# A change to a kernel

A Trainium2 kernel in Tile. Each change is traced through the code before it is run; then its result is given, and at the end why.

## The inputs

From the reference program:

~~~python
D_MODEL = 1024
BATCH = 1
SEQ = 512
DEPTH = 2
N_HEADS = 16
HEAD_DIM = D_MODEL // N_HEADS
D_FF = -(-8 * D_MODEL // (3 * 256)) * 256
N_A_LAYERS = DEPTH // 2
N_B_LAYERS = DEPTH - N_A_LAYERS
BLOCK = 128
ROPE_THETA = 10000.0
NORM_EPS = 1e-6
DILATED_BRANCHES = ((128, 1), (512, 4), (2048, 16))
DEPTH_2 = 1
HG_HEADS = 4
HG_KDIM = 128
HG_VDIM = 128
HG_KWIDTH = HG_HEADS * HG_KDIM
HG_WIDTH = HG_HEADS * HG_VDIM
DA_HEADS = 4
DA_HEAD_DIM = 64
DA_WIDTH = DA_HEADS * 2 * DA_HEAD_DIM
MIX_WIDTH = HG_WIDTH + DA_WIDTH
IN_SIZES = (HG_KWIDTH, HG_KWIDTH, HG_WIDTH, HG_WIDTH, DA_WIDTH, DA_WIDTH, DA_WIDTH)
IN_WIDTH = sum(IN_SIZES)
D_FF_2 = -(-8 * D_MODEL // (3 * 256)) * 256
CHUNK = 64
Q_BLOCK = 128
EPS = 1e-6
N_MOD = 6
_drawn_inputs = setup_inputs
def setup_inputs(seed=0):
    out = dict(first_inputs(seed))
    for name, value in second_inputs(seed + 1).items():
        if name != "x":
            out[name + "_2"] = value
    return out
def setup_inputs(seed=0):
    import zlib
    import numpy as np
    out = dict(_drawn_inputs(seed))
    spreads = {}
    factors = {'norm_mix': 3.272,
     'norm_kv': 8.0,
     'norm_ffn': 2.922,
     'norm_final': 2.708,
     'b_ada_2': 4.443,
     'norm1_w_2': 7.539,
     'hgrn_gnorm_w_2': 8.0,
     'diff_lambda_k1_2': 4.634,
     'diff_lambda_q2_2': 64.0,
     'diff_lambda_k2_2': 64.0,
     'diff_subln_w_2': 64.0,
     'norm2_w_2': 8.0,
     'final_norm_w_2': 7.678}
    for name, (base, spread) in spreads.items():
        noise = np.random.default_rng([zlib.crc32(name.encode()), seed]).standard_normal(out[name].shape)
        drawn = base * np.exp(spread * noise) if base else spread * noise
        out[name] = __import__('jax').numpy.asarray(drawn.astype(out[name].dtype))
    for name, factor in factors.items():
        out[name] = (out[name] * factor).astype(out[name].dtype)
    return out
~~~

## The kernel

This version passes the check below. Parts that the changes do not touch are left out, as marked.

~~~python
import math
from contextlib import ExitStack
import numpy as np
import concourse.bass as bass
import concourse.tile as tile
from concourse import mybir
from concourse._compat import with_exitstack
FT = mybir.dt.float32
FR = mybir.dt.float32r
U8 = mybir.dt.uint8
I32 = mybir.dt.int32
AF = mybir.ActivationFunctionType
OP = mybir.AluOpType
P = 128
T = 512
D = 1024
KT = 8
NTB = 4
FF = 2816
NF = FF // P
HALF = NF // 2
EPS = 1e-6
NEG = -1.0e30
UNIT = 16
LATE = 2
ORDER2 = (0, 1, 2, 3, 4, 5, 6, 7)
LAT = 0.2
RAWBUFS = 2
QKBUFS = 2
VEC = {}
# ... lines 31 to 36 left out
NVEC = _o
CST = {"tri": 0, "nones": 1, "mask0": 2, "ident": 3}
def weight_plan():
    tiles = []
    gains = {}
    def gain(name, width, i0):
        for hu in range(i0 // 8, len(tiles) // 8):
            gains[hu] = (name, width)
    def form_a(name, m_list, nk=KT, k0=0, c0=0):
        for m in m_list:
            for k in range(nk):
                tiles.append((name, (k0 + k) * P, c0 + m * P))
    def form_b(name, c0):
        for k in range(KT):
            for j in range(4):
                tiles.append((name, k * P, c0 + j * P))
    def pair_k(name, ca, cb):
        for k in range(KT):
            for c in (ca, cb):
                tiles.append((name, k * P, c))
    def out_proj(name, order):
        for ks in (order[:KT - LATE], order[KT - LATE:]):
            for m in range(KT):
                for k in ks:
                    tiles.append((name, k * P, m * P))
    def ffn(g, u, d):
        for half in range(2):
            for f in range(half * HALF, (half + 1) * HALF):
                form_a(g, [f])
                form_a(u, [f])
            form_a(d, range(8), nk=HALF, k0=half * HALF)
# ... lines 68 to 103 left out
PLAN, GAINS = weight_plan()
NTILES = len(PLAN)
NUNITS = -(-NTILES // UNIT)
class Core:
    def __init__(self, nc):
        self.nc = nc
        self.pe_t = 0.0
        self.act_t = 0.0
        self.dve_t = 0.0
        self.flags = {}
        self.free = list(range(8))
        self.held = []
        self.threads = []
    def mm(self, out, lhsT, rhs, start, stop, n=512, group=True):
        self.nc.tensor.matmul(out, lhsT, rhs, start=start, stop=stop, skip_group_check=not group)
        self.pe_t += n / 2400.0 * (4 if rhs.dtype == FT else 1) + 0.003
    def tr(self, out, in_, ident):
        self.nc.tensor.transpose(out, in_, ident)
        self.pe_t += 0.11
    def act(self, out, in_, func, n=512, **kw):
        self.nc.scalar.activation(out, in_, func, **kw)
        extra = sum(0.09 for k in ("scale", "bias", "accum_out") if k in kw and not isinstance(kw[k], float))
        self.act_t = max(self.act_t, self.pe_t) + n / 1200.0 + 0.06 + extra
        return self.act_t + LAT
    def _dve(self, n, rate):
        self.dve_t = max(self.dve_t, self.pe_t) + n / rate + 0.07
        return self.dve_t + LAT
    def tt(self, out, a, b, op, n=512):
        self.nc.vector.tensor_tensor(out, a, b, op)
        return self._dve(n, 960.0)
    def ts(self, out, a, s1, s2, op0, op1=None, n=512, fast=True):
        if op1 is None:
            self.nc.vector.tensor_scalar(out, a, s1, None, op0)
        else:
            self.nc.vector.tensor_scalar(out, a, s1, s2, op0, op1)
        return self._dve(n, 1920.0 if fast else 960.0)
    def stt(self, out, a, s, b, op0, op1, n=512):
        self.nc.vector.scalar_tensor_tensor(out, a, s, b, op0, op1)
        return self._dve(n, 960.0)
    def now(self):
        return self.pe_t + LAT
    def set(self, flag, t=0.0):
        self.flags[flag] = t
    def get(self, *flags):
        for f in flags:
            if f not in self.flags:
                yield f
        t = max(self.flags[f] for f in flags)
        if t > self.pe_t:
            yield t
    def alloc(self, n=1):
        if len(self.free) < n:
            yield lambda: len(self.free) >= n
        got, self.free = self.free[:n], self.free[n:]
        return got
    def reserve(self, banks):
        self.held = [b for b in banks if b not in self.free]
        self.free = [b for b in self.free if b not in banks]
    def release(self, banks):
        self.free += [b for b in banks if b not in self.held]
        self.held = [b for b in self.held if b not in banks]
    def spawn(self, gen, prio=10):
        th = [prio, len(self.threads), gen, None, 0.0]
        self.threads.append(th)
    def run(self, main):
        self.spawn(main, 1000)
        live = self.threads
        while live:
            ready = []
            for th in live:
                c = th[3]
                if c is None or (c in self.flags if isinstance(c, str) else c()):
                    ready.append(th)
            assert ready, ([(th[0], th[3]) for th in live], self.free)
            now = [th for th in ready if th[4] <= self.pe_t]
            if now:
                th = min(now, key=lambda q: (q[0], q[1]))
            else:
                th = min(ready, key=lambda q: q[4])
                self.pe_t = th[4]
# ... lines 184 to 189 left out
            if isinstance(r, (int, float)):
                th[4] = r
            else:
                th[3] = r
@with_exitstack
def kernel_body(ctx: ExitStack, tc, wst, wada, xT, vec, cst, rope, bias1, alibi, hmask, out):
    nc = tc.nc
    E = Core(nc)
    ctx.enter_context(tc.manual_schedule())
    persist = ctx.enter_context(tc.tile_pool(name="persist", bufs=1))
    wpool = ctx.enter_context(tc.tile_pool(name="wpool", bufs=3))
    tmp = ctx.enter_context(tc.tile_pool(name="tmp", bufs=2))
    psum = ctx.enter_context(tc.tile_pool(name="psum", bufs=1, space=bass.MemoryType.PSUM))
    ps = psum.tile([P, 8, 512], FT, name="ps")
    h = persist.tile([P, KT, T], FT, name="h")
    xh = persist.tile([P, KT, T], FR, name="xh")
    xl = persist.tile([P, KT, T], FR, name="xl")
    vt = persist.tile([P, NVEC], FT, name="vt")
    ident = persist.tile([P, P], FT, name="ident")
    cr = persist.tile([P, 4, P], FR, name="cr")
    ones = persist.tile([P, 1], FT, name="ones")
    mod = persist.tile([P, 48], FT, name="mod")
    sc = persist.tile([P, KT], FT, name="sc")
    acc = persist.tile([P, T], FT, name="acc")
    acc2 = persist.tile([P, T], FT, name="acc2")
    rb = persist.tile([P, T], FT, name="rb")
    rc = persist.tile([P, 4, NTB], FT, name="rc")
    gv = persist.tile([P, 64], FT, name="gv")
    def V(name, k=0, n=1):
        o, _ = VEC[name]
        return vt[:, o + k:o + k + n]
    def C(name):
        return cr[:, CST[name], :]
    raw, half_hi, half_lo = {}, {}, {}
    state = {"loaded": 0, "prepped": 0, "i": 0}
    NHALF = -(-NTILES // 8)
    def load_unit(split=1):
        u = state["loaded"]
        t = wpool.tile([P, UNIT * P], FT, name="wraw", bufs=RAWBUFS)
        n = min(UNIT, NTILES - u * UNIT) * P
        s = n // split
        for i in range(split):
            nc.sync.dma_start(t[:, i * s:(i + 1) * s], wst[u, :, i * s:(i + 1) * s])
        raw[u] = t
        state["loaded"] += 1
    def prep_half(split=1):
# ... lines 236 to 240 left out
        hi = wpool.tile([P, 1024], FR, name="whi")
        lo = wpool.tile([P, 1024], FR, name="wlo")
        g = GAINS.get(hu)
        if g is None:
            s = n // split
            for i in range(split):
                c = slice(i * s, (i + 1) * s)
                E.act(hi[:, c], src[:, c], AF.Copy, n=s)
                E.tt(lo[:, c], src[:, c], hi[:, c].bitcast(FT), OP.subtract, n=s)
        else:
            name, w = g
            for i in range(n // w):
                k = PLAN[t0 + i * (w // P)][1] // P
                c = slice(i * w, (i + 1) * w)
                E.act(hi[:, c], src[:, c], AF.Copy, scale=V(name, k), n=w)
                E.stt(lo[:, c], src[:, c], V(name, k), hi[:, c].bitcast(FT), OP.mult, OP.subtract, n=w)
        half_hi[hu], half_lo[hu] = hi, lo
        state["prepped"] += 1
    def wtile(i, n=1, look=2):
        hu = i // 8
        while state["prepped"] <= min(hu + look, NHALF - 1):
            while state["loaded"] <= min(state["prepped"] // 2 + RAWBUFS - 1, NUNITS - 1):
                load_unit()
            prep_half()
        o = (i % 8) * P
        return half_hi[hu][:, o:o + n * P], half_lo[hu][:, o:o + n * P]
    def take(n):
        i = state["i"]
        state["i"] += n
        return i
    def skip_to_unit():
        state["i"] = -(-state["i"] // UNIT) * UNIT
    def xs(k):
        return xh[:, k, :], xl[:, k, :]
    def mm3(o, w, x, first, last):
        E.mm(o, w[0], x[0], first, False)
        E.mm(o, w[0], x[1], False, False)
        E.mm(o, w[1], x[0], False, last)
    def gemm_a(bank, i0, x=xs, nk=KT, stride=1, look=2, hook=None, need=None):
        for k in range(nk):
            if need:
                yield from E.get(f"{need}{k}")
            mm3(ps[:, bank, :], wtile(i0 + k * stride, look=look), x(k), k == 0, k == nk - 1)
            if hook:
                hook(k)
            yield
    def gemm_b(banks, i0, hook=None, need=None):
        for k in range(KT):
            if hook:
                hook(k)
            if need:
                yield from E.get(f"{need}{k}")
            wh, wl = wtile(i0 + 4 * k, 4)
            for tb in range(NTB):
                o = ps[:, banks[tb], :]
                a, b = xh[:, k, tb * P:(tb + 1) * P], xl[:, k, tb * P:(tb + 1) * P]
                E.mm(o, a, wh, k == 0, False)
                E.mm(o, a, wl, False, False)
                E.mm(o, b, wh, False, k == KT - 1)
                yield
    def split_hi(k, gain=None):
        if gain is None:
            return E.act(xh[:, k, :], h[:, k, :], AF.Copy)
        return E.act(xh[:, k, :], h[:, k, :], AF.Copy, scale=V(gain, k))
    def split_lo(k, gain=None):
        if gain is None:
            return E.tt(xl[:, k, :], h[:, k, :], xh[:, k, :].bitcast(FT), OP.subtract)
        return E.stt(xl[:, k, :], h[:, k, :], V(gain, k), xh[:, k, :].bitcast(FT), OP.mult, OP.subtract)
    def square(a, k, gain=None):
        q = tmp.tile([P, T], FT, name="sq") if k else a
        if gain is None:
            return q, E.act(q, h[:, k, :], AF.Square)
        return q, E.act(q, h[:, k, :], AF.Square, scale=V(gain, k))
    def update(m, bank, tag, x=True, gain=None, scale=None, gain2=None, after=None):
        if scale is None:
            d = E.tt(h[:, m, :], ps[:, bank, :], h[:, m, :], OP.add)
        else:
            d = E.stt(h[:, m, :], ps[:, bank, :], scale(m), h[:, m, :], OP.mult, OP.add)
        E.release([bank])
        if tag is None:
            return
        yield d
        if x and after is None:
            d1 = split_hi(m, gain)
            yield d1
# ... lines 326 to 338 left out
        E.set(f"{tag}a{m}", d)
        if x and after is not None:
            yield from E.get(f"{after}{m}")
            d1 = split_hi(m, gain)
# ... lines 343 to 345 left out
    def col_sums(src, bank):
        for tb in range(NTB):
            E.mm(ps[:, bank, tb:tb + 1], src[:, tb * P:(tb + 1) * P], ones, True, True, n=16)
    def rsqrt_cols(dst, m):
        t = tmp.tile([P, 3, NTB], FT, name="rs")
        yield E.act(t[:, 0], m, AF.Ln, n=4)
        yield E.act(t[:, 1], t[:, 0], AF.Exp, scale=-0.5, n=4)
        E.tt(t[:, 2], t[:, 1], t[:, 1], OP.mult, n=4)
        E.tt(t[:, 2], t[:, 2], m, OP.mult, n=4)
        E.ts(t[:, 2], t[:, 2], -0.5, 1.5, OP.mult, OP.add, n=4)
        yield E.tt(dst, t[:, 1], t[:, 2], OP.mult, n=4)
    def rstd_cols(dst, src, bank, width):
        col_sums(src, bank)
        yield E.now()
        m = tmp.tile([P, NTB], FT, name="ms")
        yield E.ts(m, ps[:, bank, 0:NTB], 1.0 / width, EPS, OP.mult, OP.add, n=4)
        yield from rsqrt_cols(dst, m)
    def bcast(src, bank):
        for tb in range(NTB):
            E.tr(ps[:, bank, tb * P:(tb + 1) * P], src[:, tb:tb + 1].to_broadcast([P, P]), ident)
    def norm(tag, cols, banks=None, table=None, gate=None):
        yield from E.get(f"{tag}a{KT - 1}")
        if gate:
            yield from E.get(gate)
        b = banks or (yield from E.alloc())
        preload()
        yield from rstd_cols(rc[:, 0], acc, b[0], D)
# ... lines 373 to 376 left out
        yield E.now()
        E.set(f"{tag}rb", E.act(rb, ps[:, b[0], :], AF.Copy))
        if banks is None:
            E.release(b)
    LNEXP = "natural_log_exp_and_others"
    SILU = "silu_and_others"
    table = {"now": None}
    def preload(name=LNEXP):
        nc.scalar.preload_act_table_set(name)
        E.act_t += 1.3
    KEYS = (((1, 0), (3, 384)), ((2, 0),), ((0, 0),))
    QRYS = (((2, 0), (0, 384)), ((1, 0),), ((3, 0),))
    GW = (512, 256, 512)
    KPOS = {j: (g, c0) for g, bl in enumerate(KEYS) for j, c0 in bl}
    ZB = (0, 2, 4)
    PASSES = ((0, 0), (0, 1), (1, 0))
    def out_proj(tag, o, flags, xfree, upd, order=tuple(range(KT)), scale=None):
        def add_k(k):
            yield from E.get(flags[k])
            yield E.act(xh[:, k, :], o[:, k, :], AF.Copy)
            E.set(f"{tag}k{k}", E.tt(xl[:, k, :], o[:, k, :], xh[:, k, :].bitcast(FT), OP.subtract))
        def partial(m, b):
            yield E.now()
            if scale is None:
                E.tt(h[:, m, :], ps[:, b, :], h[:, m, :], OP.add)
            else:
                E.stt(h[:, m, :], ps[:, b, :], scale(m), h[:, m, :], OP.mult, OP.add)
            E.release([b])
        yield from E.get(xfree)
        for k in range(KT):
            E.spawn(add_k(k), 5)
        early, late = order[:KT - LATE], order[KT - LATE:]
        i = take(KT * KT)
        for m in range(KT):
            b = yield from E.alloc()
            for y, k in enumerate(early):
                yield from E.get(f"{tag}k{k}")
                mm3(ps[:, b[0], :], wtile(i + m * len(early) + y), xs(k), y == 0, k == early[-1])
                yield
            E.spawn(partial(m, b[0]), 3)
        i += KT * len(early)
        for m0 in range(0, KT, 4):
            banks = []
            for y, k in enumerate(late):
                yield from E.get(f"{tag}k{k}")
                for m in range(m0, m0 + 4):
                    if y == 0:
                        banks += yield from E.alloc()
                    mm3(ps[:, banks[m - m0], :], wtile(i + m * LATE + y), xs(k), y == 0, k == late[-1])
                    if k == late[-1]:
                        E.spawn(upd(m, banks[m - m0]), 3)
                    yield
            if m0:
                for k in range(KT):
                    E.set(f"{tag}r{k}", E.now())
    def ffn(tag, pool, explicit, upd, scale=None):
        ph = [pool.tile([P, T], FR, name=f"ph{i}") for i in range(HALF)]
        pl = [pool.tile([P, T], FR, name=f"pl{i}") for i in range(HALF)]
        def act_chain(half, f, bg, bu):
            if half:
                yield from E.get(f"{tag}d{f}")
            s = pool.tile([P, T], FT, name="fs", bufs=2)
            if explicit:
                yield E.act(s, ps[:, bg, :], AF.Silu)
                d = E.tt(s, ps[:, bu, :], s, OP.mult)
            else:
                yield from E.get(f"{tag}rb")
                g = pool.tile([P, T], FT, name="fg", bufs=2)
                u = pool.tile([P, T], FT, name="fu", bufs=2)
                d = E.tt(g, ps[:, bg, :], rb, OP.mult)
                E.tt(u, ps[:, bu, :], rb, OP.mult)
                yield d
                yield E.act(s, g, AF.Silu)
                d = E.tt(s, s, u, OP.mult)
            E.release([bg, bu])
            yield d
            yield E.act(ph[f], s, AF.Copy)
            E.set(f"{tag}p{half}_{f}", E.tt(pl[f], s, ph[f].bitcast(FT), OP.subtract))
        for half in range(2):
            for f in range(HALF):
                bg, bu = yield from E.alloc(2)
                first = half == 0 and f == 0
                yield from gemm_a(bg, take(KT), need=f"{tag}x" if first else None)
                yield from gemm_a(bu, take(KT))
                E.spawn(act_chain(half, f, bg, bu), 4)
            for m in range(KT):
                b = yield from E.alloc()
                hook = (lambda k: E.set(f"{tag}d{k}", E.now())) if m == KT - 1 else None
                yield from gemm_a(b[0], take(HALF), lambda k: (ph[k], pl[k]), nk=HALF,
                                  need=f"{tag}p{half}_" if m == 0 else None, hook=hook)
                E.spawn(upd(m, b[0], half), 3)
    nc.sync.dma_start(h[:, 0, :], xT[:, 0, :])
    load_unit(split=4)
    nc.sync.dma_start(vt, vec)
    nc.sync.dma_start(h[:, 1, :], xT[:, 1, :])
    craw = tmp.tile([P, 4, P], FT, name="craw", tag="sq")
    nc.sync.dma_start(craw, cst)
    nc.sync.dma_start(h[:, 2, :], xT[:, 2, :])
    load_unit()
    for k in range(3, KT):
        nc.sync.dma_start(h[:, k, :], xT[:, k, :])
    nc.vector.memset(ones, 1.0)
    preload()
    def make_vz(pool):
        vz = [pool.tile([P, NTB, 2, P], FR, name=f"vz{i}") for i in range(2)]
        for t in vz:
            nc.gpsimd.memset(t.bitcast(FT), 0.0)
        return vz
    def evac_v(tag, pool, p, bank, vz, keep=False):
        yield from E.get(f"{tag}0rb")
        f = pool.tile([P, T], FT, name="vT", bufs=2)
        d = E.tt(f, ps[:, bank, :], rb, OP.mult)
        E.release([] if keep else [bank])
        if keep:
            E.set("Az1_-1", d)
        yield d
        if p:
            yield from E.get(f"{tag}pv{p - 1}")
        b = yield from E.alloc()
        for j in range(NTB):
            E.tr(ps[:, b[0], j * P:(j + 1) * P], f[:, j * P:(j + 1) * P], ident)
        yield E.now()
        z = ps[:, b[0], :].rearrange("p (j hd e) -> p j hd e", j=NTB, hd=2)
        hi = [vz[0][:, :, hd, hd * 64:(hd + 1) * 64] for hd in range(2)]
        for hd in range(2):
            d = E.act(hi[hd], z[:, :, hd, :], AF.Copy, n=256)
        yield d
        for hd in range(2):
            d = E.tt(vz[1][:, :, hd, hd * 64:(hd + 1) * 64], z[:, :, hd, :], hi[hd].bitcast(FT), OP.subtract, n=256)
        E.release(b)
        E.set(f"{tag}v{p}", d)
    def gemm_two(banks, i0, hook=None, need=None):
        for k in range(KT):
            if hook:
                hook(k)
            if need:
                yield from E.get(f"{need}{k}")
            for y in range(2):
                mm3(ps[:, banks[y], :], wtile(i0 + 2 * k + y), xs(k), k == 0, k == KT - 1)
            yield
    def pv(tag, p, w, vz, o):
        b = yield from E.alloc()
        first = True
        for j in (1, 3, 2, 0):
            g, c0 = KPOS[j]
            yield from E.get(f"{tag}w{g}_{p}", f"{tag}v{p}")
            n = T - P * j
            for x, y in PASSES:
                for hd in range(2):
                    E.mm(ps[:, b[0], j * P:], vz[x][:, j, hd, :], w[g][y][:, hd, c0:c0 + n], first, True, n=n,
                         group=False)
                    first = False
        E.set(f"{tag}pv{p}", E.now())
        yield E.now()
        E.set(f"{tag}o{p}", E.act(o[:, p, :], ps[:, b[0], :], AF.Copy))
        E.release(b)
    def attention0(pool):
        o = pool.tile([P, KT, T], FT, name="o")
        vz = make_vz(pool)
        qk = {}
        def evac_qk(p, which, bank, scale, keep=False):
            yield from E.get("A0rb")
            f = pool.tile([P, T], FT, name="qkf", bufs=2)
            d = E.stt(f, ps[:, bank, :], scale, rb, OP.mult, OP.mult)
            E.release([] if keep else [bank])
            if keep:
                E.set("Az2_-1", d)
            yield d
            if p >= QKBUFS:
                yield from E.get(f"Aqk{p - QKBUFS}")
            hi = pool.tile([P, T], FR, name=which + "hi", bufs=QKBUFS)
            lo = pool.tile([P, T], FR, name=which + "lo", bufs=QKBUFS)
            qk[which, p] = (hi, lo)
            yield E.act(hi, f, AF.Copy)
            E.set(f"A{which}{p}", E.tt(lo, f, hi.bitcast(FT), OP.subtract))
        def first_hook(k):
            if k == 0:
                for kk in range(2):
                    split_hi(kk, "norm_mix0")
                    E.set(f"A0x{kk}", split_lo(kk, "norm_mix0"))
                nc.scalar.activation(cr, craw, AF.Copy)
                nc.vector.tensor_copy(ident, craw[:, 3, :])
            if k + 2 < KT:
                split_hi(k + 2, "norm_mix0")
                E.set(f"A0x{k + 2}", split_lo(k + 2, "norm_mix0"))
            q, d = square(acc, k)
            if k:
                d = E.tt(acc, acc, q, OP.add)
            E.set(f"A0a{k}", d)
        def pair(p):
# ... lines 567 to 569 left out
            def chain(g):
# ... lines 571 to 573 left out
                t = e[g] = pool.tile([P, 2, GW[g]], FT, name=f"e{g}")
# ... lines 575 to 580 left out
                hi = pool.tile([P, 2, GW[g]], FR, name=f"sph{g}")
                lo = pool.tile([P, 2, GW[g]], FR, name=f"spl{g}")
                sp[g] = (hi, lo)
                yield E.act(hi, t, AF.Copy, n=n)
                E.set(f"As{g}_{p}", E.tt(lo, t, hi.bitcast(FT), OP.subtract, n=n))
            def weights(g):
# ... lines 587 to 590 left out
                if last:
                    E.release((ZB[g], ZB[g] + 1))
                yield d
                if p:
                    yield from E.get(f"Apv{p - 1}")
                hi = pool.tile([P, 2, GW[g]], FR, name=("wh0", "wh1", "sph2")[g])
                lo = pool.tile([P, 2, GW[g]], FR, name=("wl0", "wl1", "spl2")[g])
                w[g] = (hi, lo)
                yield E.act(hi, e[g], AF.Copy, n=n)
                d = E.tt(lo, e[g], hi.bitcast(FT), OP.subtract, n=n)
                E.set(f"Ae{g}_{p}")
                E.set(f"Aw{g}_{p}", d)
            def suffix(j):
                g, c0 = KPOS[j]
                for hd in range(2):
                    for j2 in range(3, j - 1, -1):
                        g2, c2 = KPOS[j2]
                        n = T - P * j2
                        for i in range(2):
                            E.mm(ps[:, ZB[g] + hd, c0 + P * (j2 - j):c0 + T - P * j],
                                 C("tri") if j2 == j else C("nones"), sp[g2][i][:, hd, c2:c2 + n],
                                 False, True, n=n, group=False)
            yield from E.get(f"Aq{p}", f"Ak{p}")
            q, kk = qk["q", p], qk["k", p]
            for g, blocks in enumerate(KEYS):
                yield from E.get(f"Az{g}_{p - 1}")
                for a, b in PASSES:
                    for j, c0 in blocks:
                        for hd in range(2):
                            r = slice(hd * 64, hd * 64 + 64)
                            E.mm(ps[:, ZB[g] + hd, c0:c0 + T - P * j], kk[a][r, j * P:(j + 1) * P],
                                 q[b][r, j * P:], (a, b) == (0, 0) and c0 == 0, False, n=T - P * j, group=False)
                for j, c0 in blocks:
                    for hd in range(2):
                        E.mm(ps[:, ZB[g] + hd, c0:c0 + P], C("ident"), C("mask0"), False, True, n=P, group=False)
                E.spawn(chain(g), 10)
            E.set(f"Aqk{p}", E.now())
            yield from E.get(f"As0_{p}")
            suffix(3)
            yield from E.get(f"As1_{p}")
            suffix(1)
            E.spawn(weights(0), 10)
            suffix(2)
            E.spawn(weights(1), 10)
            yield from E.get(f"As2_{p}")
            suffix(0)
            for g in range(2):
                E.set(f"Asp{g}_{p}", E.now())
            E.spawn(weights(2), 10)
            yield from pv("A", p, w, vz, o)
            E.set(f"Asp2_{p}", E.now())
        state["i"] = 0
        prep_half(split=2)
        E.reserve(range(6))
        E.set("Az0_-1")
        E.spawn(norm("A0", "Arc", (4,)), 5)
        for p in range(8):
            if p == 0:
                b = yield from E.alloc(2)
                yield from gemm_two(b, take(2 * KT), hook=first_hook, need="A0x")
                E.spawn(evac_qk(p, "q", b[0], 0.125), 4)
                E.spawn(evac_qk(p, "k", b[1], 1.0), 4)
                E.spawn(pair(p), 10 + p)
            for which, scale in (("q", 0.125), ("k", 1.0))[:2 * (p > 0)]:
                if p >= QKBUFS:
                    yield from E.get(f"Aqk{p - QKBUFS}")
                early = (p, which) == (1, "q")
                b = (5,) if early else (yield from E.alloc())
                yield from gemm_a(b[0], take(KT))
                E.spawn(evac_qk(p, which, b[0], scale, early), 4)
                if which == "k":
                    E.spawn(pair(p), 10 + p)
            if p >= 2:
                yield from E.get(f"Av{p - 2}")
            b = (yield from E.alloc()) if p else (3,)
            yield from gemm_a(b[0], take(KT))
            E.spawn(evac_v("A", pool, p, b[0], vz, not p), 4)
        E.set("Ax", E.now())
        yield from out_proj("O0", o, [f"Ao{k}" for k in range(KT)], "Ax",
                            lambda m, b: update(m, b, "F0", gain="norm_ffn0", after="O0r"))
    def ada(pool):
        tiles = []
        def load():
            i = len(tiles)
            if i < 6 * KT:
                wt = pool.tile([P, D], FT, name="adaw", bufs=4)
                nc.sync.dma_start(wt, wada[i // KT, i % KT])
                tiles.append(wt)
        yield from E.get("F0rb")
        for _ in range(3):
            load()
        yield E.pe_t + 15.0
        yield E.act(sc, V("c", 0, KT), AF.Silu, n=8)
        for j in range(6):
            a = pool.tile([P, D], FT, name="adacc", bufs=2)
            for k in range(KT):
                i = j * KT + k
                if k == 0:
                    d = E.ts(a, tiles[i], sc[:, k:k + 1], None, OP.mult, n=D)
                else:
                    d = E.stt(a, tiles[i], sc[:, k:k + 1], a, OP.mult, OP.add, n=D)
                load()
                yield max(E.pe_t + 4.0, d)
            b = yield from E.alloc()
            for m in range(KT):
                E.mm(ps[:, b[0], m:m + 1], a[:, m * P:(m + 1) * P], ones, True, True, n=16)
            yield E.now()
            E.tt(mod[:, j * 8:j * 8 + 8], ps[:, b[0], 0:8], V("b_ada", j * 8, 8), OP.add, n=8)
            E.release(b)
        E.set("mod", E.now())
    X0 = (0, 4, 6)
    def softmax_rows(s, g, banks, bias, mx, den):
        d = 0.0
        c = X0[g]
        for i, c0 in QRYS[g]:
            n = P * (i + 1)
            for hd in range(2):
                nc.vector.tensor_tensor_reduce(s[:, hd, c0:c0 + n], ps[:, banks[hd], c0:c0 + n], bias[:, T - n:],
                                               1.0, 2 * NEG, OP.add, OP.max, mx[:, c:c + 1])
                d = E._dve(n + 20, 960.0)
                c += 1
        cs = slice(X0[g], c)
        yield E.ts(mx[:, cs], mx[:, cs], -1.0, None, OP.mult, n=4)
        c = X0[g]
        for i, c0 in QRYS[g]:
            n = P * (i + 1)
            for hd in range(2):
# ... lines 718 to 723 left out
    def attention1(pool):
        o = pool.tile([P, KT, T], FT, name="o")
        vz = make_vz(pool)
        bias = pool.tile([P, T], FT, name="bias")
        rp = pool.tile([P, 2, T], FT, name="rp")
        nc.sync.dma_start(bias, bias1)
        nc.sync.dma_start(rp, rope)
        qk = {}
        def evac_qk(p, which, bank, scale, x):
            yield from E.get("Brope")
            if x >= 2:
                yield from E.get(f"Bf{x - 2}")
            f = pool.tile([P, T], FT, name="rf", bufs=2)
            fs = pool.tile([P, T], FT, name="rfs", bufs=2)
            t1 = pool.tile([P, T], FT, name="rt", bufs=2)
            d = E.act(f, ps[:, bank, :], AF.Copy)
            for q4 in range(4):
                s4 = q4 ^ 1
                nc.sync.dma_start(fs[q4 * 32:(q4 + 1) * 32, :], f[s4 * 32:(s4 + 1) * 32, :])
            E.stt(t1, ps[:, bank, :], scale, rp[:, 0, :], OP.mult, OP.mult)
            E.release([bank])
            yield d + 2.4
            yield E.stt(fs, fs, scale, rp[:, 1, :], OP.mult, OP.mult)
            yield E.tt(t1, t1, fs, OP.add)
            if p >= 2:
                yield from E.get(f"Bqk{p - 2}")
            hi = pool.tile([P, T], FR, name=which + "hi", bufs=2)
            lo = pool.tile([P, T], FR, name=which + "lo", bufs=2)
            qk[which, p] = (hi, lo)
            yield E.act(hi, t1, AF.Copy)
            d = E.tt(lo, t1, hi.bitcast(FT), OP.subtract)
            E.set(f"Bf{x}")
            E.set(f"B{which}{p}", d)
        def rope_scale():
            yield from E.get("B0rb")
            for i in range(2):
                d = E.tt(rp[:, i, :], rp[:, i, :], rb, OP.mult)
            E.set("Brope", d)
        def pair(p):
            last = p == 7
            mx = pool.tile([P, 8], FT, name="mx", bufs=2)
            den = pool.tile([P, 8], FT, name="den", bufs=2)
            s, w = [None] * 3, [None] * 3
            def rows(g):
                s[g] = pool.tile([P, 2, GW[g]], FT, name=f"s{g}")
                yield from softmax_rows(s[g], g, (ZB[g], ZB[g] + 1), bias, mx, den)
                c = X0[g]
                for i, c0 in QRYS[g]:
                    n = P * (i + 1)
                    for hd in range(2):
                        a = s[g][:, hd, c0:c0 + n]
                        if g == 2:
                            d = E.act(a, a, AF.Copy, scale=den[:, c:c + 1], n=n)
                        else:
                            d = E.ts(a, a, den[:, c:c + 1], None, OP.mult, n=n)
                        c += 1
                E.set(f"Bs{g}_{p}", d)
            def weights(g):
                n = 2 * GW[g]
                yield E.now()
                z = ps[:, ZB[g]:ZB[g] + 2, 0:GW[g]]
                if p:
                    yield from E.get(f"Bpv{p - 1}")
                hi = pool.tile([P, 2, GW[g]], FR, name=f"wh{g}")
                lo = pool.tile([P, 2, GW[g]], FR, name=f"wl{g}")
                w[g] = (hi, lo)
                yield E.act(hi, z, AF.Copy, n=n)
                d = E.tt(lo, z, hi.bitcast(FT), OP.subtract, n=n)
                E.set(f"Bz{g}_{p}", d)
                E.set(f"Bw{g}_{p}", d)
                if last:
                    E.release((ZB[g], ZB[g] + 1))
            yield from E.get(f"Bq{p}", f"Bk{p}")
            q, kk = qk["q", p], qk["k", p]
            for g, blocks in enumerate(QRYS):
                if p:
                    yield from E.get(f"Bz{g}_{p - 1}")
                for a, b in PASSES:
                    for i, c0 in blocks:
                        n = P * (i + 1)
                        for hd in range(2):
                            r = slice(hd * 64, hd * 64 + 64)
                            E.mm(ps[:, ZB[g] + hd, c0:c0 + n], q[b][r, i * P:(i + 1) * P], kk[a][r, 0:n],
                                 (a, b) == (0, 0) and c0 == 0, (a, b) == (1, 0), n=n, group=False)
                E.spawn(rows(g), 10)
            E.set(f"Bqk{p}", E.now())
            for g in range(3):
                yield from E.get(f"Bs{g}_{p}")
                for i, ci in QRYS[g]:
                    for j in range(i + 1):
                        gj, cj = KPOS[j]
                        for hd in range(2):
                            cc = cj + P * (i - j)
                            E.tr(ps[:, ZB[gj] + hd, cc:cc + P], s[g][:, hd, ci + P * j:ci + P * (j + 1)], ident)
            for g in range(3):
                E.spawn(weights(g), 10)
            yield from pv("B", p, w, vz, o)
# ... lines 821 to 853 left out
    def explicit_x(bank, gain, shift, tag):
        ts = []
        for k in range(KT):
            t = tmp.tile([P, T], FT, name="ut", tag="sq")
            d = E.tt(t, ps[:, bank, :], h[:, k, :], OP.mult)
            yield d
            d = E.act(t, t, AF.Identity, scale=gain(k), bias=shift(k))
            d = E.act(xh[:, k, :], t, AF.Copy)
            yield d
            E.set(f"{tag}x{k}", E.tt(xl[:, k, :], t, xh[:, k, :].bitcast(FT), OP.subtract))
    def mod_col(j):
        return lambda k: mod[:, j * 8 + k:j * 8 + k + 1]
    ga, gb = gv[:, 0:8], gv[:, 8:16]
    def modulation():
        yield from E.get("mod")
        for g, j, names in ((ga, 8, ("norm1", "norm_final")), (gb, 32, ("norm2",))):
            E.ts(g, mod[:, j:j + 8], 1.0, None, OP.add, n=8)
            for n in names:
                d = E.tt(g, g, V(n, 0, 8), OP.mult, n=8)
        E.set("mods", d)
    def norm_in():
# ... lines 875 to 879 left out
        m = tmp.tile([P, NTB], FT, name="ms")
# ... lines 881 to 896 left out
    def norm_mid(tag, gain, shift):
        yield from E.get(f"{tag}a{KT - 1}")
        b = yield from E.alloc(2)
        preload()
        yield from rstd_cols(rc[:, 0], acc, b[0], D)
        bcast(rc[:, 0], b[1])
        yield E.now()
        yield from explicit_x(b[1], gain, shift, tag)
        preload(SILU)
        E.release(b)
    def head_norm(pool, bank, width, gain, dst):
        yield E.now()
        q = pool.tile([P, T], FT, name="hsq", bufs=2)
        d = E.act(q, ps[:, bank, :], AF.Square)
        yield d
        E.act(dst, ps[:, bank, :], AF.Copy)
        c = tmp.tile([P, NTB], FT, name="hc")
        yield from rstd_cols(c, q, bank, width)
        bcast(c, bank)
        yield E.now()
        yield E.stt(dst, dst, gain, ps[:, bank, :], OP.mult, OP.mult)
    def layer2(pool):
        o = pool.tile([P, KT, T], FT, name="o")
        vh = pool.tile([P, NTB, 512], FT, name="vh")
        va = pool.tile([P, NTB, 512], FT, name="va")
        hm = pool.tile([P, 7, P], U8, name="hm")
        hmf = pool.tile([P, 7, P], FT, name="hmf", tag="at", bufs=2)
# ... lines 924 to 926 left out
        def setup():
            t = gv[:, 32:48]
            l0, l1 = V("lb", 0, 4), V("lb", 4, 4)
            nc.vector.tensor_copy(hm, hmf)
            E.tt(t[:, 0:4], l0, l1, OP.max, n=4)
            E.tt(t[:, 4:8], l0, t[:, 0:4], OP.subtract, n=4)
            E.tt(t[:, 8:12], l1, t[:, 0:4], OP.subtract, n=4)
            lp = pool.tile([P, 2, 64], FT, name="lp")
            for i in range(2):
                nc.vector.tensor_tensor_reduce(lp[:, i, :], V("lam", 128 * i, 64), V("lam", 128 * i + 64, 64), 1.0,
                                               0.0, OP.mult, OP.add, t[:, 12 + i:13 + i])
                d = E._dve(64, 960.0)
            yield d
            yield E.act(t[:, 4:14], t[:, 4:14], AF.Exp, n=10)
            E.tt(t[:, 0:4], t[:, 4:8], t[:, 8:12], OP.add, n=4)
            nc.vector.reciprocal(t[:, 0:4], t[:, 0:4])
            E.tt(lb, t[:, 4:8], t[:, 0:4], OP.mult, n=4)
            E.ts(om, lb, -1.0, 1.0, OP.mult, OP.add, n=4)
            E.tt(nlam, t[:, 13:14], t[:, 12:13], OP.subtract, n=1)
            E.ts(nlam, nlam, -0.2, None, OP.add, n=1)
            E.set("Csetup", E.ts(sub, V("subln"), 0.8, None, OP.mult, n=1))
        def evac_f(hd, bank):
            yield from E.get("Csetup")
            if hd >= 2:
                yield from E.get(f"Chgo{hd - 2}")
            f = pool.tile([P, T], FT, name="hf", bufs=2)
            k = pool.tile([P, T], FT, name="hk", bufs=2)
            fq[hd] = [f, k]
            yield E.act(f, ps[:, bank, :], AF.Sigmoid)
            E.release([bank])
            yield E.ts(f, f, om[:, hd:hd + 1], lb[:, hd:hd + 1], OP.mult, OP.add)
            E.set(f"Cf{hd}", E.ts(k, f, -1.0, 1.0, OP.mult, OP.add))
        def evac_q(hd, bank):
            if hd >= 2:
                yield from E.get(f"Chgo{hd - 2}")
            q = pool.tile([P, T], FT, name="hq", bufs=2)
            fq["q", hd] = q
            E.set(f"Chq{hd}", E.act(q, ps[:, bank, :], AF.Copy))
            E.release([bank])
        def evac_a(hd, which, bank):
            if hd >= 1:
                yield from E.get(f"Cqk{hd - 1}")
            hi = pool.tile([P, T], FR, name=which + "hi")
            lo = pool.tile([P, T], FR, name=which + "lo")
            qk[which, hd] = (hi, lo)
            scale = 0.125 if which == "q" else 1.0
            yield E.act(hi, ps[:, bank, :], AF.Copy, scale=scale)
            d = E.stt(lo, ps[:, bank, :], scale, hi.bitcast(FT), OP.mult, OP.subtract)
            E.release([bank])
            E.set(f"C{which}{hd}", d)
        def evac_g(hd, bank):
            yield from E.get(f"Chgo{hd}")
            sg = pool.tile([P, T], FT, name="sg", tag="hf", bufs=2)
            yield E.act(sg, ps[:, bank, :], AF.Silu)
            E.release([bank])
            E.set(f"Co{hd}", E.tt(o[:, hd, :], o[:, hd, :], sg, OP.mult))
        def vcols(dst, flag):
            b = yield from E.alloc(4)
            yield from gemm_b(b, take(32))
            def evac():
                yield E.now()
                for tb in range(NTB):
                    d = E.act(dst[:, tb, :], ps[:, b[tb], :], AF.Copy)
                    E.release([b[tb]])
                E.set(flag, d)
            E.spawn(evac(), 4)
        def one(evac, *args, need=None):
            b = yield from E.alloc()
            yield from gemm_a(b[0], take(KT), need=need)
            E.spawn(evac(*args, b[0]), 4)
        def hgrn(heads):
            for hd in heads:
# ... lines 999 to 1001 left out
                at = pool.tile([P, 10, P], FT, name="at", bufs=2)
                a4 = at[:, 0:4, :]
                def blocks(b):
                    for t4 in range(4):
                        c = slice(t4 * P, (t4 + 1) * P)
                        E.mm(ps[:, b, c], k[:, c], q[:, c], True, True, n=P)
# ... lines 1008 to 1012 left out
                E.tt(a4, p4, ident[:, None, :].to_broadcast([P, 4, P]), OP.mult)
                E.release(b)
                size = T
                for lv in range(9):
                    hh = 1 << lv
                    yield d
                    b = yield from E.alloc()
                    if lv < 7:
                        blocks(b[0])
                    elif lv == 7:
                        E.mm(ps[:, b[0], 0:P], k[:, 0:P], q[:, P:2 * P], True, True, n=P)
                        E.mm(ps[:, b[0], P:2 * P], k[:, 2 * P:3 * P], q[:, 3 * P:], True, True, n=P)
                    else:
                        for s in range(2):
                            E.mm(ps[:, b[0], s * 256:(s + 1) * 256], k[:, s * P:(s + 1) * P], q[:, 256:], True, True,
                                 n=256)
                    yield E.now()
# ... lines 1030 to 1044 left out
                    elif lv == 7:
                        E.act(at[:, 4:6, :], p4[:, 0:2, :], AF.Copy, n=256)
                    else:
                        d = E.act(at[:, 6:10, :], p4, AF.Copy)
                    E.release(b)
                yield from E.get("Cvh")
                yield d
                b = yield from E.alloc()
                steps = [(s, at[:, s, :], s, 1) for s in range(4)]
                steps += [(0, at[:, 4, :], 1, 1), (2, at[:, 5, :], 3, 1)]
                steps += [(0, at[:, 6:8, :], 2, 2), (1, at[:, 8:10, :], 2, 2)]
                for x, (s, r, t0, nt) in enumerate(steps):
                    E.mm(ps[:, b[0], t0 * P:(t0 + nt) * P], vh[:, s, hd * P:(hd + 1) * P], r, x == 0, True,
                         n=nt * P, group=False)
                yield from head_norm(pool, b[0], P, V("gnorm"), o[:, hd, :])
                E.release(b)
                E.set(f"Chgo{hd}", E.dve_t)
        AB = (0, 2, 0)
        TB = (0, 2, 1)
        def attn():
            for hd in range(4):
                yield from E.get("Cva")
                al = pool.tile([P, T], FT, name="al")
                nc.sync.dma_start(al, alibi[hd])
                avh = pool.tile([P, NTB, P], FR, name="avh")
                avl = pool.tile([P, NTB, P], FR, name="avl")
                src = va[:, :, hd * P:(hd + 1) * P]
                yield E.act(avh, src, AF.Copy)
                dv = E.tt(avl, src, avh.bitcast(FT), OP.subtract)
                yield from E.get(f"Cq{hd}", f"Ck{hd}")
                q, kk = qk["q", hd], qk["k", hd]
                mx = pool.tile([P, 8], FT, name="mx")
                den = pool.tile([P, 8], FT, name="den")
                s, w = [None] * 3, [None] * 3
                def rows(g):
                    s[g] = pool.tile([P, 2, GW[g]], FT, name=f"s{g}")
# ... lines 1081 to 1093 left out
                def weights(g):
                    n = GW[g]
                    yield E.now()
                    z = ps[:, TB[g], 0:n]
                    hi = pool.tile([P, n], FR, name=f"wh{g}")
                    lo = pool.tile([P, n], FR, name=f"wl{g}")
                    w[g] = (hi, lo)
                    yield E.act(hi, z, AF.Copy, n=n)
                    E.set(f"Cw{g}_{hd}", E.tt(lo, z, hi.bitcast(FT), OP.subtract, n=n))
                for g, blocks in enumerate(QRYS):
                    if g == 2:
                        yield E.dve_t
                    for a, b in PASSES:
                        for i, c0 in blocks:
                            n = P * (i + 1)
                            for m in range(2):
                                r = slice(m * 64, m * 64 + 64)
                                E.mm(ps[:, AB[g] + m, c0:c0 + n], q[b][r, i * P:(i + 1) * P], kk[a][r, 0:n],
                                     (a, b) == (0, 0) and c0 == 0, (a, b) == (1, 0), n=n, group=False)
                    E.spawn(rows(g), 10)
                    yield E.now()
                E.set(f"Cqk{hd}", E.now())
                for g in range(3):
                    yield from E.get(f"Cs{g}_{hd}")
                    for i, ci in QRYS[g]:
                        for j in range(i + 1):
                            gj, cj = KPOS[j]
                            cc = cj + P * (i - j)
                            E.tr(ps[:, TB[gj], cc:cc + P], s[g][:, 0, ci + P * j:ci + P * (j + 1)], ident)
                for g in range(3):
                    E.spawn(weights(g), 10)
                first = True
                for j in (1, 3, 2, 0):
                    g, c0 = KPOS[j]
                    yield from E.get(f"Cw{g}_{hd}")
                    n = T - P * j
                    for x, y in PASSES:
                        E.mm(ps[:, 3, j * P:], (avh, avl)[x][:, j, :], w[g][y][:, c0:c0 + n], first, True, n=n,
                             group=False)
                        first = False
                yield from head_norm(pool, 3, P, sub, o[:, 4 + hd, :])
                E.set(f"Co{4 + hd}", E.dve_t)
            E.release(range(4))
        E.spawn(setup(), 8)
        E.spawn(hgrn((0, 2)), 10)
        E.spawn(hgrn((1, 3)), 11)
        for hd in range(2):
            yield from one(evac_f, hd, need="L2x" if hd == 0 else None)
            yield from one(evac_q, hd)
        yield from vcols(vh, "Cvh")
        yield from vcols(va, "Cva")
        for hd in range(2, 4):
            yield from one(evac_f, hd)
            yield from one(evac_q, hd)
        yield lambda: all(b in E.free for b in range(4))
        E.reserve(range(4))
        E.spawn(attn(), 9)
        for hd in range(4):
            for which in ("q", "k"):
                yield from one(evac_a, hd, which)
        for hd in range(4):
            yield from one(evac_g, hd)
        E.set("Cx", E.now())
        yield from E.get("L2h")
        yield from out_proj("O2", o, [f"Co{k}" for k in range(KT)], "Cx",
                            lambda m, b: update(m, b, "F2", x=False, scale=mod_col(2)), ORDER2, mod_col(2))
    def final():
        yield from E.get(f"Za{KT - 1}")
        b = yield from E.alloc(2)
        preload()
        yield from rstd_cols(rc[:, 0], acc, b[0], D)
        bcast(rc[:, 0], b[1])
        yield E.now()
        for k in range(KT):
            E.stt(h[:, k, :], h[:, k, :], V("final", k), ps[:, b[1], :], OP.mult, OP.mult)
            nc.sync.dma_start(out[:, k, :], h[:, k, :])
    def down(nxt, **kw):
        def upd(m, b, half):
            return update(m, b, nxt if half else None, scale=kw.get("scale"), x=kw.get("x", True),
                          gain2=kw.get("gain2"))
        return upd
    def main():
        with tc.tile_pool(name="attn0", bufs=1) as pool:
            yield from attention0(pool)
        with tc.tile_pool(name="ffn0", bufs=1) as pool:
# ... lines 1179 to 1184 left out
        with tc.tile_pool(name="attn1", bufs=1) as pool:
            yield from attention1(pool)
        with tc.tile_pool(name="ffn1", bufs=1) as pool:
            E.spawn(norm("F1", "F1rc", table=SILU), 2)
            yield from ffn("F1", pool, False, down("L2", x=False, gain2="norm_final"))
        with tc.tile_pool(name="layer2", bufs=1) as pool:
            E.spawn(norm_in(), 2)
            yield from layer2(pool)
        with tc.tile_pool(name="ffn2", bufs=1) as pool:
            E.spawn(norm_mid("F2", lambda k: gb[:, k:k + 1], mod_col(3)), 2)
            yield from ffn("F2", pool, True, down("Z", x=False, scale=mod_col(5)))
        yield from final()
    E.run(main())
def _cols(a):
    return np.ascontiguousarray(a.reshape(-1, P).T)
def _constants():
    f = np.float32
    s = np.arange(P)
    cst = np.stack([
        np.where(s[:, None] >= s[None, :], -1.0, 0.0),
        -np.ones((P, P)),
        np.where(s[:, None] >= s[None, :], NEG, 0.0),
        np.eye(P),
# ... lines 1208 to 1249 left out
_ORDER = ("wst", "wada", "xT", "vec", "cst", "rope", "bias1", "alibi", "hmask")
def kernel(**inputs):
# ... lines 1252 to 1255 left out
    args = [nc.dram_tensor(n, arrays[n].shape, mybir.dt.from_np(arrays[n].dtype), kind="ExternalInput").ap()
            for n in _ORDER]
    out = nc.dram_tensor("out", (P, KT, T), FT, kind="ExternalOutput").ap()
# ... lines 1259 to 1264 left out
~~~

## The check

Each version is built for the chip and then run in the instruction-level simulator with its race detector on. The run must end, and the outputs must be finite and agree with the reference within bounds. A version can fail by a data race, a semaphore race, a deadlock, NaN or inf, wrong values, a read of memory that it has not written, or a refusal by the build. The simulator fills memory that was never written with NaN and refuses most reads of bytes that still belong to an earlier tile. Tile gives a tile its slot at its first write; tiles of one tag take their slots in the order in which the code first writes them, while other ready work may be reordered; a deadlock over slots is found when the kernel is built.

## Change 1, to the kernel above

~~~diff
--- before.py
+++ after.py
@@ -284,6 +284,15 @@
             if hook:
                 hook(k)
             yield
+    def gemm_two(banks, i0, hook=None, need=None, sk=1, sm=KT):
+        for k in range(KT):
+            if hook:
+                hook(k)
+            if need:
+                yield from E.get(f"{need}{k}")
+            for y in range(2):
+                mm3(ps[:, banks[y], :], wtile(i0 + sk * k + sm * y, look=2 - y if sm > 1 else 2), xs(k), k == 0, k == KT - 1)
+            yield
     def gemm_b(banks, i0, hook=None, need=None):
         for k in range(KT):
             if hook:
@@ -455,9 +464,11 @@
         for half in range(2):
             for f in range(HALF):
                 bg, bu = yield from E.alloc(2)
-                first = half == 0 and f == 0
-                yield from gemm_a(bg, take(KT), need=f"{tag}x" if first else None)
-                yield from gemm_a(bu, take(KT))
+                if half == 0 and f == 0:
+                    yield from gemm_two((bg, bu), take(2 * KT), need=f"{tag}x")
+                else:
+                    yield from gemm_a(bg, take(KT))
+                    yield from gemm_a(bu, take(KT))
                 E.spawn(act_chain(half, f, bg, bu), 4)
             for m in range(KT):
                 b = yield from E.alloc()
@@ -505,15 +516,6 @@
             d = E.tt(vz[1][:, :, hd, hd * 64:(hd + 1) * 64], z[:, :, hd, :], hi[hd].bitcast(FT), OP.subtract, n=256)
         E.release(b)
         E.set(f"{tag}v{p}", d)
-    def gemm_two(banks, i0, hook=None, need=None):
-        for k in range(KT):
-            if hook:
-                hook(k)
-            if need:
-                yield from E.get(f"{need}{k}")
-            for y in range(2):
-                mm3(ps[:, banks[y], :], wtile(i0 + 2 * k + y), xs(k), k == 0, k == KT - 1)
-            yield
     def pv(tag, p, w, vz, o):
         b = yield from E.alloc()
         first = True
@@ -647,7 +649,7 @@
         for p in range(8):
             if p == 0:
                 b = yield from E.alloc(2)
-                yield from gemm_two(b, take(2 * KT), hook=first_hook, need="A0x")
+                yield from gemm_two(b, take(2 * KT), hook=first_hook, need="A0x", sk=2, sm=1)
                 E.spawn(evac_qk(p, "q", b[0], 0.125), 4)
                 E.spawn(evac_qk(p, "k", b[1], 1.0), 4)
                 E.spawn(pair(p), 10 + p)
@@ -691,9 +693,19 @@
                     d = E.stt(a, tiles[i], sc[:, k:k + 1], a, OP.mult, OP.add, n=D)
                 load()
                 yield max(E.pe_t + 4.0, d)
+            b = yield from E.alloc(2)
+            for y in range(2):
+                E.mm(ps[0:1, b[y], :], ones, a[:, y * 512:(y + 1) * 512], True, True)
+            yield E.now()
+            row = pool.tile([1, D], FT, name="adar", bufs=2)
+            for y in range(2):
+                d = E.act(row[:, y * 512:(y + 1) * 512], ps[0:1, b[y], :], AF.Copy)
+                E.release([b[y]])
+            r8 = pool.tile([KT, P], FT, name="ada8", bufs=2)
+            nc.sync.dma_start(r8, row)
+            yield d + 3.0
             b = yield from E.alloc()
-            for m in range(KT):
-                E.mm(ps[:, b[0], m:m + 1], a[:, m * P:(m + 1) * P], ones, True, True, n=16)
+            E.tr(ps[:, b[0], 0:KT], r8, ident[0:KT, 0:KT])
             yield E.now()
             E.tt(mod[:, j * 8:j * 8 + 8], ps[:, b[0], 0:8], V("b_ada", j * 8, 8), OP.add, n=8)
             E.release(b)
@@ -1137,9 +1149,12 @@
         E.spawn(setup(), 8)
         E.spawn(hgrn((0, 2)), 10)
         E.spawn(hgrn((1, 3)), 11)
-        for hd in range(2):
-            yield from one(evac_f, hd, need="L2x" if hd == 0 else None)
-            yield from one(evac_q, hd)
+        b = yield from E.alloc(2)
+        yield from gemm_two(b, take(2 * KT), need="L2x")
+        E.spawn(evac_f(0, b[0]), 4)
+        E.spawn(evac_q(0, b[1]), 4)
+        yield from one(evac_f, 1)
+        yield from one(evac_q, 1)
         yield from vcols(vh, "Cvh")
         yield from vcols(va, "Cva")
         for hd in range(2, 4):
~~~

### Trace

1. Hunks in order.
 - `gemm_two` moves from beside `evac_v` to beside `gemm_b`, gains `sk`, `sm` and a `look` of `2 - y` when `sm > 1`. Touches `whi`/`wlo` (bufs 3) and two PSUM banks.
 - `ffn`: the first pair (half 0, f 0) uses `gemm_two((bg, bu), take(2 * KT), need=f"{tag}x")`.
 - Old `gemm_two` removed.
 - `attention0`: call passes `sk=2, sm=1`.
 - `ada`: eight one-column matmuls become two [1,512] matmuls, ACT copies into `adar` [1,1024], a DMA into `ada8` [8,128], and a transpose into one bank.
 - `layer2`: f0 and q0 done together by `gemm_two`, two banks at once.

2. Names for the moved function. It uses `wtile`, `mm3`, `xs`, `ps`, `E`, all defined above its new place in `kernel_body`. In `attention0`, `i0 + 2 * k + 1 * y` equals the old index, and `sm > 1` is false, so `look=2`. Index and lookahead are unchanged there.

3. Weight slots in the `ffn` call. Question: can two half units in use plus lookahead exceed three slots? Take `i0 = 8u`. `take` amounts on the printed paths are 8, 16, 32, 64 and 11-tile downs in eights (88), and skipping goes to multiples of 16, so `i0` is a multiple of 8.
 - k=0, y=0: `wtile(8u, look=2)`, hu = u, prepares through u+2. Half u+2 takes the slot of u-1, whose matmuls were issued earlier.
 - k=0, y=1: index 8u+8, hu = u+1, look 1, again through u+2. Nothing new.
 - k=3: indices 8u+3 and 8u+11, offsets 3·128 in each half. Live halves u, u+1, u+2 fill exactly three slots.
 - k=7: indices 8u+7 and 8u+15, the last columns of each half.
 With look 2 on y=1, u+3 would have displaced u while later k still read it; `look=2 - y if sm > 1 else 2` is what prevents that.

4. What follows. The next `gemm_a` starts at 8u+16, hu = u+2, look 2, and prepares u+3 and u+4 into the slots of u and u+1. Every matmul on those was already emitted, so the release precedes the new write in program order. Raw tiles are loaded to `prepped // 2 + 1`, the same rule as before. The internals of `prep_half` are partly left out; its slot use is visible through the two `wpool.tile` lines.

5. Which weights. Old: gate at `take(KT)`, up at the next `take(KT)`. New: bank bg gets i0+k, bank bu gets i0+8+k. `form_a(g, [f])` then `form_a(u, [f])` give exactly that order. Each bank is its own accumulation group: `k == 0` starts it and `k == KT - 1` ends it. The Trainium skill's PSUM page clears written bits only in the bank of the output, so interleaving banks loses no partial sum.

6. Flags. `need` gives `F0x0..7`, `F1x0..7`, `F2x0..7`, the same names the gate gemm waited on earlier. Each k now feeds two matmul sets after its flag, so the up gemm also reads `xh`/`xl` only after they are written.

7. Banks in `ffn`: the allocation of two is unchanged. Could the norm thread be starved of banks? Main cannot allocate its second pair before x7 is ready, as before; nothing new is held.

8. `ada` matmuls. `E.mm(ps[0:1, b[y], :], ones, a[:, y * 512:(y + 1) * 512], True, True)`: stationary [128,1], moving [128,512], output [1,512] fp32, exactly one 2 KiB bank. Contraction is over 128 partitions on both operands. Both are fp32. `ones` is set by the memset at the start and `a` by the k=0..7 chain. For y=0 columns 0..511, for y=1 columns 512..1023.

9. Copy out. ACT reads `ps[0:1, b[y], :]`, one partition, just written, and writes `row[:, y*512:...]`; both halves, hence all 1024 elements, are filled before the DMA. `E.release([b[y]])` comes after the read is emitted, so a later PE write to that bank is a tracked dependency. `AF.Copy` is a filler function of every activation set, so Silu tables do not matter.

10. The DMA. `nc.sync.dma_start(r8, row)`: destination [8,128] over 8 partitions, source [1,1024] in one partition; both hold 1024 fp32. Does the builder demand equal shapes? No printed line decides it and the Trainium skill does not say. On the machine, the flat order maps row element 128m+p to r8[m,p]. The source steps only along its one partition and the destination steps partitions in dim 0, which satisfies the DMA page's partition rule. Neither side runs past its tensor. This remains the one uncertain point.

11. Ordering of that DMA. `yield d + 3.0` is only a time estimate; the real order comes from Tile's dependencies: ACT write of `row` before the DMA, DMA before the transpose's read of `r8`. Could the wait on the SP queue block weight loads into a cycle? The DMA waits on ACT, which waits on two PE matmuls emitted before it; those depend on nothing emitted later. Program order is a valid execution order, hence no cycle. With bufs 2, j=2 reuses the `adar` slot of j=0 after that DMA, and the `ada8` slot after that transpose.

12. Transpose. `E.tr(ps[:, b[0], 0:KT], r8, ident[0:KT, 0:KT])`: in [8,128], identity [8,8], output [128,8]. Column m, partition p holds r8[m,p] = the sum of a over partitions at column 128m+p. The old matmul put the sum of `a[:, m * P + p]` at `ps[p, m]`. Equal. The `E.tt` into `mod[:, j*8:j*8+8]` therefore gets the same numbers; for j=5 columns 40..47.

13. Space and lifetime. `adar` adds 8 KiB and `ada8` 1 KiB per partition. If the pool is the `ffn0` one (the spawn is left out), `ph`/`pl` are 44 KiB, `fs`/`fg`/`fu` 12, `adaw` 16, `adacc` 8, so about 89 KiB with the additions; `attention0` alone lists about 90. Time: 48 steps of 4 µs plus 15, plus perhaps 4 for each j, is about 235, while one ffn is 528·3·0.216, about 342. The thread still ends inside it on these estimates.

14. `ada` banks: it holds none when it asks for two, releases both before asking for one. No hold and wait.

15. `layer2`. Old takes were f0 (8), q0 (8); new is one take of 16 with stride 8, so step 3 applies. `evac_f(0, b[0])` and `evac_q(0, b[1])` match their banks. `hf`, `hk` and `hq` are still first written for head 0 before head 1. Question: do two held banks block `norm_in`, whose body is mostly left out? Main then holds 2 instead of 1 out of 8, and the ffn1 downs release theirs in `update`, which leaves 6. The local `b` clashes with nothing visible: the inner functions bind their own, and `all(b in E.free for b in range(4))` has its own scope.

16. Weighing. The reordering of gemms holds exactly within three weight slots, the new mod path is arithmetically the old one, and bank and queue orders close. The riskiest new access is `nc.sync.dma_start(r8, row)`: its bytes are closed by the two `E.act(row[...])` writes and by equal counts of 1024; only a shape check of the builder could refuse it. Forecast: it passes, with refusal by the build as the main alternative.

Verdict before the run: it passes the check (chance of passing: 77 in 100).

### Result

The version passed the check.

## Why change 1 passed

A near version deadlocked:

~~~text
DeadlockException: Deadlock detected!
Tile wraw_2560 (needed by I-2561, InstDMACopy from kernel.py::232) is waiting for a slot of tag 'wraw' (without tag= or offset=, a tile's tag is its name) of pool 'wpool' (bufs=2); all of that tag's slots are held by wraw_2362, wraw_2473.
Tile whi_2482 (needed by I-2484, InstActivation from kernel.py::124) is waiting for a slot of tag 'whi' (without tag= or offset=, a tile's tag is its name) of pool 'wpool' (bufs=3); all of that tag's slots are held by whi_2364, whi_2398, whi_2475.
If the tiles on a line above must be live at the same time, raise bufs= for their tag or give some of them another tag.
[cut]
~~~

From that version to this one:

~~~diff
--- before.py
+++ after.py
@@ -292,5 +292,5 @@
                 yield from E.get(f"{need}{k}")
             for y in range(2):
-                mm3(ps[:, banks[y], :], wtile(i0 + sk * k + sm * y), xs(k), k == 0, k == KT - 1)
+                mm3(ps[:, banks[y], :], wtile(i0 + sk * k + sm * y, look=2 - y if sm > 1 else 2), xs(k), k == 0, k == KT - 1)
             yield
     def gemm_b(banks, i0, hook=None, need=None):
~~~

The easiest place to break was the weight ring. `whi` and `wlo` have `bufs=3`, and the strided calls read two 8-tile halves in step: with i0 = 8u, y=0 reads half u and y=1 reads half u+1, and both stay in use until k=7. `wtile` prepares through `hu + look`. At k=0, y=0 that is u+2; at y=1, `look=2 - y` gives (u+1)+1, again u+2. Three halves fill three slots, and u+3 is first asked for by the next gemm, when every read of u has been emitted.

In the near version y=1 used look 2, so the first write of u+3 was due at k=0 while u still had reads at k=1 to 7 to come. The message shows that shape: `whi_2482` waits while `whi_2364`, `whi_2398` and `whi_2475` hold all three slots, likely u+3 against u, u+1 and u+2. The `wraw` line is likely its consequence, a raw tile whose half cannot be prepared. Which strided call it was, `ffn` or `layer2`, is not printed. The deciding rule comes from the code's buffer count, the message's slot rule and the written order that `tc.manual_schedule()` keeps on every engine. In `attention0`, `sm=1` walks tiles in order, one half after another, so look 2 is safe there.

The trace in hindsight. The forecast was right. Step 3 decided it: it walked k=0, 3 and 7, counted three live halves for three slots and named `look=2 - y if sm > 1 else 2` as the guard. One clause there is false: u+3 "would have displaced u"; the message shows `whi_2482` waiting for a slot, a deadlock, with nothing overwritten. The recounted space holds, 89 and 90 KiB, and so does 342 µs for the ffn; step 13's own terms for the thread, 48·4 + 15 + 6·4, give 231 µs, a little under its 235. The pass settles step 10's doubt for this build and simulator: `nc.sync.dma_start(r8, row)` was accepted and gave right values; a chip was not run. Steps 13 and 15 leaned on left-out lines, the `ada` pool and `norm_in`.

To carry over. When a loop is changed to read two weight halves in step instead of one after the other, recount live halves plus lookahead against the tag's `bufs` at the first trip of the second stream, before the first stream's last read.
